# A change to a kernel

A Trainium2 kernel in raw Bass. Each change is traced through the code before it is run; then its result is given, and at the end why.

## The inputs

From the reference program:

~~~python
D_MODEL = 1024
BATCH = 1
SEQ = 256
DEPTH = 2
CTX_LEN = 256
GRID_W = 64
N_EVEN = (DEPTH + 1) // 2
N_ODD = DEPTH // 2
A_GROUPS = 4
A_GROUP_DIM = 128
A_WIDTH = A_GROUPS * A_GROUP_DIM
A_CHUNK = 128
B_HEADS = 4
B_HEAD_DIM = 128
B_WIDTH = B_HEADS * B_HEAD_DIM
B_CONV = 3
GDN_CHUNK = 64
AB_SPLITS = (A_WIDTH, 2 * A_WIDTH, 2 * A_WIDTH + 3 * B_WIDTH, 2 * A_WIDTH + 4 * B_WIDTH,
             2 * A_WIDTH + 4 * B_WIDTH + 2 * B_HEADS)
AB_IN = 2 * A_WIDTH + 4 * B_WIDTH + 4 * B_HEADS
AB_MIX = A_WIDTH + B_WIDTH
C_HEADS = 8
C_NOPE = 128
C_ROPE = 64
C_VDIM = 128
C_Q_LORA = 384
C_KV_LORA = 256
C_IN = C_Q_LORA + C_KV_LORA + C_ROPE
Q_BLOCK = 128
ROPE_THETA = 10000.0
D_FF = 2816
FFN_CONV = 3
EPS = 1e-6
DEPTH_2 = 1
HEAD_DIM = 64
MIX_WIDTH = D_MODEL
N_HEADS_A = (MIX_WIDTH // 2) // HEAD_DIM
N_HEADS_B = (MIX_WIDTH // 2) // HEAD_DIM
D_NOPE = HEAD_DIM
D_ROPE = HEAD_DIM // 2
KV_RANK = 2 * HEAD_DIM
V_DIM = HEAD_DIM
IDX_HEADS = 8
IDX_DIM = HEAD_DIM
TOPK_MAX = 256
def setup_inputs(seed=0):
    out = dict(first_inputs(seed))
    for name, value in second_inputs(seed + 1).items():
        if name != "x":
            out[name + "_2"] = value
    return out
def setup_inputs(seed=0):
    import zlib
    import numpy as np
    out = dict(_drawn_inputs(seed))
    spreads = {}
    factors = {'a_ln_g': 5.429,
     'a_ln_b': 7.828,
     'b_norm_g': 3.759,
     'mla_q_norm_g': 8.0,
     'mla_kv_norm_g': 4.925,
     'kv_norm_g_2': 8.0,
     'norm_cross_g_2': 8.0,
     'norm_mem_g_2': 8.0,
     'norm_mlp_g_2': 9.67,
     'norm_final_g_2': 7.434}
    for name, (base, spread) in spreads.items():
        noise = np.random.default_rng([zlib.crc32(name.encode()), seed]).standard_normal(out[name].shape)
        drawn = base * np.exp(spread * noise) if base else spread * noise
        out[name] = __import__('jax').numpy.asarray(drawn.astype(out[name].dtype))
    for name, factor in factors.items():
        out[name] = (out[name] * factor).astype(out[name].dtype)
    return out
~~~

## The kernel

This version passes the check below. Parts that the changes do not touch are left out, as marked.

~~~python
from contextlib import ExitStack
import concourse.bass as bass
from concourse import mybir
P = 128
D = 1024
KC = D // P
SEQ = 256
T2 = 2 * SEQ
D_FF = 2816
FC = D_FF // P
D_FF_2 = 4096
HEADS = 4
# ... lines 13 to 214 left out
def two_blocks_kernel(nc, x_in, mem_in, a_head, a_stream, w_stream, cols, gdn_tables, late_tables, ident, ws_t, bs_row, ln_rows, w_uk, w_uv, out):
# ... lines 216 to 219 left out
    with ctx:
# ... lines 221 to 378 left out
        def col(name, j=0):
            return C[:, COL_AT[name] + j:COL_AT[name] + j + 1]
        def gtab(name, j=0):
            return GTAB[:, GDN_AT[name] + j * P:GDN_AT[name] + (j + 1) * P]
        def ltab(name, j=0, w=SEQ):
            return LTAB[:, LATE_AT[name] + j * w:LATE_AT[name] + (j + 1) * w]
        def sem(name):
            return ctx.enter_context(nc.semaphore(name))
        cols_in, x_ready, gdn_in, ws_in, late_in, uk_in, mem_ready, out_done = map(
            sem, ("cols_in", "x_ready", "gdn_in", "ws_in", "late_in", "uk_in", "mem_ready", "out_done"))
        a_first = [sem(f"a_first{i}") for i in range(4)]
        w_landed = [sem(f"w_landed{i}") for i in range(4)]
        a_landed = [sem(f"a_landed{i}") for i in range(2)]
        w_high, w_low, pe_done, tile_out, a_used = map(sem, ("w_high_ready", "w_low_ready", "pe_done", "tile_out", "a_used"))
        cond_ready, mod_ready, init, m_sum, m_rows, m_done = map(
            sem, ("cond_ready", "mod_ready", "init", "m_sum", "m_rows", "m_done"))
        m_acc = [sem(f"m_acc_{engine}") for engine in ("gpsimd", "vector")]
        n_sq, n_early, n_ss, n_root, n_std, n_bc, n_xn, n_hi, n_lo = map(sem, ("n_sq", "n_early", "n_ss", "n_root", "n_std", "n_bc", "n_xn", "n_hi", "n_lo"))
        conv_mid, conv_done, silu_done, act_done, act_hi, act_lo = map(sem, ("conv_mid", "conv_done", "silu_done", "act_done", "act_hi", "act_lo"))
        dve_step, act_step = sem("dve_step"), sem("act_step")
        names = ("l2_sq l2_ss l2_root l2_std l2_bc l2_done g_rows g_in g_soft g_tr g_tok g_cs g_cum g_exp g_be gb_r gb_d gb_e gb_at gb_q gb_k "
                 "gv_t gv_vb gv_k lv_ct lv_m lv_m1 lv_x lv_tu uw_ready u_out w_out s_init on_sq on_ss on_root on_std on_bc on_n on_y on_hi y_b "
                 "vt_t vt_out ln_mean ln_sq ln_std ln_r ln_n ln_g ln_v sp_s sp_y sp_hi y_a").split()
        G = {n: sem(n) for n in names}
        sc_w, sc_v, sc_s, sc_state = ([sem(f"{n}{d}") for d in range(2)] for n in ("scan_w", "scan_v", "scan_s", "scan_state"))
        names = ("rp_m rp_d at_s at_m at_p at_n at_t at_pt at_o at_hi at_y ol_out ol_o ix_l ix_r ix_a am_ready we_t we_ready ct_t ct_out "
                 "ql_m ql_out").split()
        A = {n: sem(n) for n in names}
        class Layer:
            def __init__(self, name, heads, key_tiles, per_group, a0, e0, masked, scale):
                self.name, self.heads, self.kt, self.per, self.a0, self.e0 = name, heads, key_tiles, per_group, a0, e0
                self.n, self.masked, self.scale = 2 * heads, masked, scale
                self.groups = self.n // per_group
                self.banks = BK[0:2] if masked else [BK[0], BK[1], PL[0]]
                self.lag = per_group + (5 if name == "dsa" else 3)
                self.steps = self.n - per_group + self.lag + 1
        MLA = Layer("mla", 8, 4, 2, 0, 0, False, 192 ** -0.5)
        DSA = Layer("dsa", 8, 2, 4, 16, 8, True, 96 ** -0.5)
        DIL = Layer("dil", 8, 2, 4, 32, 12, True, 64 ** -0.5)
        CRS = Layer("cross", 4, 2, 2, 48, 16, False, 256 ** -0.5)
        LAT = slice(SEQ, T2)
        CTX = slice(0, SEQ)
        ROPE1 = [(MQ[:, 8 + i, :], T0["uq"] + 8 + i, "m") for i in range(4)] + [(KR[:, LAT], T0["in1"] + 5, "m")]
        ROPE2 = [(PJ[:, i, :], T0["in2"] + i, "32" if i in (4, 5, 7) else "64") for i in (10, 11, 12, 13, 8, 4, 5, 7, *range(14, 22))]
        SIDE = 16
        ROTATE_AT = {j: [r for r in (2 * j, 2 * j + 1) if r < len(ROPE2)] for j in range(SIDE)}
        INDEX_AT, TOP_AT, LATENT_AT = range(4, 8), range(8, 16), range(10, 14)
        def chunk_place(st, k, d):
            c = k if d == 0 else 3 - k
            return c, (c // 2) * 2 + d, 64 * (c % 2)
        def q_decayed(st, q):
            tl, d = q // 2, q % 2
            at = st * SEQ + tl * P
            return QG0[:, tl, :, :] if d == 0 else QKV[:, 0:HEADS, at:at + P]
        def squares(name, k):
            width = NORMS[NORM_I[name]][2]
            if name == "n1_1":
                return SQN[:, k, :]
            return TMP[:, k, :] if width == T2 else TMP[:, k, SEQ:T2]
        TURNS = [(3, 6), (13, 16)]
        LEVELS = [(lev, q) for lev in range(6) for q in range(4)]
        block = ctx.enter_context(nc.Block())
        @block.tensor
        def _(pe):
            mm = nc.tensor.matmul
            def mm3(out_, wh, wl, xh, xl, first, last):
                mm(out_, wh, xh, start=first, stop=False)
                mm(out_, wh, xl, start=False, stop=False)
                return mm(out_, wl, xh, start=False, stop=last)
            def weights(n, off=0):
                pe.wait_ge(w_low, n + 1 + off)
            def free_bank(t, off=0):
                pe.wait_ge(tile_out, t + 1 + off)
            def tile(n, t, x, width, off=0):
                weights(n, off)
                free_bank(t, off)
                for k in range(KC):
                    w = slice(k * P, (k + 1) * P)
                    last = mm3(PL[t % 2][:, 0:width], wh(n)[:, w], wl(n)[:, w], HH[:, k, x], HL[:, k, x], k == 0, k == KC - 1)
                last.then_inc(pe_done, 1)
# ... lines 459 to 470 stand in the diff
                            last = mm3(PL[(t + j) % 2][:, 0:width], wh(n + j)[:, w], wl(n + j)[:, w], HH[:, k, x], HL[:, k, x], k == 0, k == KC - 1)
                            if k == KC - 1:
                                last.then_inc(pe_done, 1)
            def mod_pair(h, acc, b, at, off=0):
                for s in range(2):
                    pe.wait_ge(m_acc[s], 1 - s + PAIR_OPS[s] * (h + 1 + off))
                for j in range(2):
                    for s in range(2):
                        c = 2 * (2 * h + j - at) + s + 4 * off
                        last = mm(BK[b][:, ds(c, 1)], acc[:, h % 2, s, j * P:(j + 1) * P], ONES[:, 0:1], start=True, stop=True)
                last.then_inc(m_done, 1)
            def norm_sum(name):
                _, nch, width = NORMS[NORM_I[name]]
                chunks = [0, *range(EARLY, nch)] if name in SUMMED else range(nch)
                for k in chunks:
                    if name in SUMMED and k == 0:
                        pe.wait_ge(n_early, (EARLY - 1) * (SUMMED.index(name) + 1))
                    else:
                        pe.wait_ge(n_sq, NORM_C0[name] + k + 1)
                    for t in range(width // P):
                        last = mm(SUMS[t][:, 0:1], squares(name, k)[:, t * P:(t + 1) * P], ONES[:, 0:1], start=(k == 0), stop=(k == nch - 1))
                last.then_inc(n_ss, 1)
            def norm_spread(name):
                pe.wait_ge(n_std, NORM_I[name] + 1)
                for t in range(NORMS[NORM_I[name]][2] // P):
                    last = mm(BK[0][:, t * P:(t + 1) * P], STD[:, 8 + t:9 + t].to_broadcast([P, P]), ID[:], start=True, stop=True)
                last.then_inc(n_bc, 1)
            def norm(name):
                norm_sum(name)
                norm_spread(name)
            pe.wait_ge(init, 1)
            pe.wait_ge(cond_ready, 1)
            for g in range(4):
                pe.wait_ge(a_first[g], 16)
                for k in range(KC):
                    at = COL_AT["cond"] + 2 * k
                    last = mm(MROWS[g][0:2, :], C[:, at:at + 2], A16[:, 4 * g + k // 2, k % 2 * 512:(k % 2 + 1) * 512], start=(k == 0), stop=(k == KC - 1))
                last.then_inc(m_sum, 1)
                if g == 0:
                    norm_sum("n1_0")
            pe.wait_ge(cols_in, 32)
            for m in range(A_FIRST):
                pe.wait_ge(m_rows, m // 4 + 1)
                nc.tensor.transpose(BK[1][:, 2 * m:2 * m + 2], MR[0:2, m // 4, m % 4 * P:(m % 4 + 1) * P], ID[0:2, 0:2]).then_inc(a_used, 1)
            norm_spread("n1_0")
            first_tiles("in0", "n1_0", slice(0, T2), T2)
            for s in (2, 3):
                tile(s, s, slice(0, T2), T2)
            mod_pair(0, ACC0, 5, 0)
            with pe.Fori(1, 5) as i:
                for s in range(4):
                    tile(s, s, slice(0, T2), T2, 4 * i)
                    if s % 2:
                        mod_pair((s - 3) // 2, ACC0, 5, 0, 2 * i)
            def lengths(j):
                pe.wait_ge(G["l2_sq"], j + 1)
                for t in range(4):
                    last = mm(BK[0][:, 8 * t + j:8 * t + j + 1], SQL[:, j % 4, t * P:(t + 1) * P], ONES[:, 0:1], start=True, stop=True)
                last.then_inc(G["l2_ss"], 1)
            for t in range(20, 24):
                tile(t, t, slice(0, T2), T2)
                if t % 2:
                    mod_pair((t - 3) // 2, ACC0, 5, 0)
                if t in (20, 22):
                    for j in range(2 * (t - 20), 2 * (t - 20) + 4):
                        lengths(j)
            tile(24, 24, slice(0, T2), T2)
            mod_pair(PAIRS_IN - 1, ACC0, 5, 0)
            pe.wait_ge(G["l2_std"], 1)
            for j in range(8):
                if j >= 4:
                    pe.wait_ge(G["l2_done"], j - 3)
                for t in range(4):
                    last = mm(BK[1 + j % 4][:, t * P:(t + 1) * P], L2[:, 1, 8 * t + j:8 * t + j + 1].to_broadcast([P, P]), ID[:], start=True, stop=True)
                last.then_inc(G["l2_bc"], 1)
            pe.wait_ge(G["g_soft"], 1)
            for t in range(4):
                last = nc.tensor.transpose(BK[0][:, 40 * t:40 * t + 40], GT[0:40, t * P:(t + 1) * P], ID[0:40, 0:40])
            last.then_inc(G["g_tr"], 1)
            pe.wait_ge(G["g_tok"], 1)
# ... lines 551 to 729 left out
            def down(layer, ah, al, width):
                name = f"dn{layer}"
                def one(m, i, per, first):
                    t = T0[name] + m
                    free_bank(t, per * i)
                    for k in range(FC):
                        n, w = B0[name] + 3 * m + k // 8, slice(k % 8 * P, (k % 8 + 1) * P)
                        if k % 8 == 0:
                            weights(n, 3 * per * i)
# ... lines 739 to 774 left out
            def chunks(name, per, xh, xl, ready):
                done = -1
                for m in range(dict((s, n) for s, _, n in STAGES)[name]):
                    t = T0[name] + m
                    free_bank(t)
                    for k in range(per):
                        n, w = B0[name] + (m * per + k) // 8, slice((m * per + k) % 8 * P, ((m * per + k) % 8 + 1) * P)
                        if n != done:
                            weights(n)
# ... lines 784 to 788 left out
            def moving(name, xh, xl, x0, some, toks, per_tile):
                for b in some:
                    n = B0[name] + b
                    weights(n)
                    first, final = b % per_tile == 0, b % per_tile == per_tile - 1
                    for tok in range(toks):
                        t = T0[name] + (b // per_tile) * toks + tok
                        if first:
                            free_bank(t)
# ... lines 798 to 951 left out
            def down2(i):
                for m in range(2):
                    t = T0["dn2"] + m
                    free_bank(t, 2 * i)
                    for k in range(32):
                        n, w = B0["dn2"] + 4 * m + k // 8, slice(k % 8 * P, (k % 8 + 1) * P)
                        if k % 8 == 0:
                            weights(n, 8 * i)
# ... lines 960 to 1131 left out
        def norm_dst(name, k, low):
            if name in NORM_OUT:
                return NORM_OUT[name][low][:, k, :]
            x = CTX if name == "mem" else LAT if NORMS[NORM_I[name]][2] == SEQ else slice(0, T2)
            return (HL if low else HH)[:, k, x]
# ... lines 1137 to 1139 left out
        def _(act):
            f = nc.scalar.activation
            steps = [0]
            def link(ins):
                steps[0] += 1
                ins.then_inc(act_step, 1)
                act.wait_ge(act_step, steps[0])
            def split(n, off=0):
                if n >= NBLK:
                    return
                act.wait_ge(w_landed[n % 4], 16 * (n // 4 + 1) + 4 * off)
                if n >= 2:
                    act.wait_ge(pe_done, DONE_BLOCK[slot_before(n)] + off)
                f(wh(n), RAW[:, n % 4, :], ACT.Copy).then_inc(w_high, 1)
            def done(t, off=0):
                act.wait_ge(pe_done, DONE_TILE[t] + off)
            def norm_start(name):
                i = NORM_I[name]
                f(SM[:, 32 + i:33 + i], col("one"), ACT.Sqrt)
                if NORM_S0[name]:
                    act.wait_ge(n_lo, NORM_S0[name])
                if i:
                    act.wait_ge(n_xn, NORM_C0[name])
            def square(name, k, ready):
                act.wait_ge(*ready)
                f(squares(name, k), norm_src(name, k), ACT.Square).then_inc(n_sq, 1)
            def norm_root(name):
                i = NORM_I[name]
                width = NORMS[i][2]
                features = {"cq": 384, "ckv": 256, "kv2": 128}.get(name, D)
                act.wait_ge(n_ss, i + 1)
                for t in range(width // P):
                    last = f(STD[:, t:t + 1], SUMS[t][:, 0:1], ACT.Sqrt, scale=1.0 / features, bias=col("eps"))
                last.then_inc(n_root, 1)
            def norm_high(name, some=None):
                _, nch, width = NORMS[NORM_I[name]]
                if name not in SPLIT:
                    return
                for k in some or range(nch):
                    act.wait_ge(n_xn, NORM_C0[name] + k + 1)
                    if name in MODULATED:
                        layer, part = MODULATED[name]
                        act.wait_ge(mod_ready, {"n1_0": 1, "n2_0": 2}.get(name, 3))
                        for x, s in streams(name):
                            last = f(norm_dst(name, k, 0)[:, x], TMP[:, k, x], ACT.Identity, bias=MOD[:, layer, part, k, s:s + 1])
                        last.then_inc(n_hi, 1)
                    else:
                        f(norm_dst(name, k, 0), TMP[:, k, 0:width], ACT.Copy).then_inc(n_hi, 1)
            def norm_end(name):
                norm_root(name)
                norm_high(name)
            def norm(name, ready):
                norm_start(name)
                for k in range(NORMS[NORM_I[name]][1]):
                    square(name, k, ready(k))
                norm_end(name)
            def residuals(name, per, then):
                norm_start(then)
                for m in range(KC):
                    if m:
                        square(then, m - 1, (tile_out, T0[name] + m + 2))
                    for k in range(per):
                        split(B0[name] + per * m + k + lead(name))
                square(then, KC - 1, (tile_out, T0[name] + KC + 2))
                norm_end(then)
            def conv_in(t, k, cv, taps, width, it=0, per=0):
                act.wait_ge(pe_done, DONE_TILE[t] + per * it)
                act.wait_ge(conv_done, cv + k + 1 + per * it)
                n = width // SEQ
                f(XP[:, k % 2, 0:n, 1:SEQ + 1], PL[t % 2][:, 0:width].rearrange("p (s t) -> p s t", s=n), ACT.Copy)
                f(C1[:, k % 2, 0:width], PL[t % 2][:, 0:width], ACT.Identity, scale=C[:, ds(taps + 3 * k + 1 + 3 * per * it, 1)]).then_inc(tile_out, 1)
            act.dma_start(C[:], cols).then_inc(cols_in, 16)
            act.dma_start(ID[:], ident).then_inc(cols_in, 16)
            act.wait_ge(cols_in, 32)
            cond = C[:, COL_AT["cond"]:COL_AT["cond"] + 16]
            f(cond, cond, ACT.Silu).then_inc(cond_ready, 1)
            norm_start("n1_0")
            for k in range(KC):
                square("n1_0", k, (x_ready, 16))
            norm_root("n1_0")
            for g in range(4):
                act.wait_ge(m_sum, g + 1)
                f(MR[0:2, g, :], MROWS[g][0:2, :], ACT.Copy).then_inc(m_rows, 1)
            for j in range(2):
                f(SM[:, j:j + 1], col("one"), ACT.Copy).then_inc(tile_out, 1)
            split(0)
            norm_high("n1_0")
            split(1)
            with act.Fori(0, 2) as i:
                for s in range(4):
                    split(s + 2, 4 * i)
                    done(s, 4 * i)
                    f(UVF[:, ds(s * T2 + 4 * T2 * i, T2)], PL[s % 2][:], ACT.Gelu).then_inc(tile_out, 1)
            with act.Fori(0, 3) as i:
                for s in range(4):
                    split(8 + s + 2, 4 * i)
                    conv_in(8 + s, s, 0, COL_AT["bconv"], T2, i, 4)
                    act.wait_ge(conv_done, s + 3 + 4 * i)
                    f(QKVF[:, ds(s * T2 + 4 * T2 * i, T2)], C1[:, s % 2, :], ACT.Silu).then_inc(silu_done, 1)
            act.wait_ge(silu_done, 12)
            for t in range(20, 24):
                split(t + 2)
                if t in (20, 22):
                    for j in range(2 * (t - 20), 2 * (t - 20) + 4):
                        if j >= 4:
                            act.wait_ge(G["l2_ss"], j - 3)
                        f(SQL[:, j % 4, :], QKV[:, j, :], ACT.Square).then_inc(G["l2_sq"], 1)
                done(t)
                f(GATE[:, t - 20, :], PL[t % 2][:], ACT.Silu).then_inc(tile_out, 1)
            act.wait_ge(G["l2_ss"], 8)
            f(L2[:, 0, :], BK[0][:, 0:32], ACT.Sqrt, bias=col("eps")).then_inc(G["l2_root"], 1)
            split(26)
            done(24)
            act.wait_ge(G["g_rows"], 1)
            f(GA[0:8, :], PL[0][0:8, :], ACT.Identity, bias=C[0:8, COL_AT["dt_bias"]:COL_AT["dt_bias"] + 1])
            link(f(GT[32:40, :], PL[0][32:40, :], ACT.Sigmoid))
            f(SM[:, 2:3], col("one"), ACT.Copy).then_inc(tile_out, 1)
            link(f(GB[0:8, :], GA[0:8, :], ACT.Abs))
            link(f(GB[0:8, :], GB[0:8, :], ACT.Exp, scale=-1.0))
            f(SM[0:8, 4:5], C[0:8, COL_AT["a_log"]:COL_AT["a_log"] + 1], ACT.Exp)
            f(GB[0:8, :], GB[0:8, :], ACT.Ln, bias=C[0:8, COL_AT["one"]:COL_AT["one"] + 1]).then_inc(G["g_in"], 1)
            def values(st, k):
                for tl, at in enumerate(TURNS[st]):
                    if k - at in (1, 2):
                        y, d = 2 * st + tl, k - at - 1
                        act.wait_ge(G["gv_t"], y + 1)
                        for h in range(HEADS):
                            last = f(VB[:, 2 * tl + d, h, :], PL[0][:, h * P:(h + 1) * P], ACT.Identity, scale=GTOK[:, y, 32 + 4 * d + h:33 + 4 * d + h])
                        last.then_inc(G["gv_vb"], 1)
            def spatial_gate(k):
                if k in (10, 12):
                    for t in (k - 10, k - 9):
                        act.wait_ge(G["vt_t"], t + 1)
                        f(UV[:, 4:8, t * P:(t + 1) * P], PL[t % 2][:].rearrange("p (a b) -> p a b", a=4), ACT.Copy, accum_out=SM[:, 50 + t:51 + t]).then_inc(G["vt_out"], 1)
                if k in (14, 15):
                    act.wait_ge(G["ln_mean"], 1)
                    for t in (2 * k - 28, 2 * k - 27):
                        if t:
                            act.wait_ge(G["ln_sq"], t)
                        f(STD[:].rearrange("p (a b) -> p a b", a=4), UV[:, 4:8, t * P:(t + 1) * P], ACT.Square, bias=SM[:, 54 + t:55 + t], accum_out=SM[:, 58 + t:59 + t]).then_inc(G["ln_sq"], 1)
                if k == 16:
                    act.wait_ge(G["ln_sq"], 4)
                    f(SM[:, 58:62], SM[:, 58:62], ACT.Sqrt, scale=1.0 / 512, bias=col("eps")).then_inc(G["ln_std"], 1)
            def out_squares(st):
                f(ONQ[:], QKV[:, 8:12, st * SEQ:(st + 1) * SEQ], ACT.Square).then_inc(G["on_sq"], 1)
            def out_root(st):
                act.wait_ge(G["on_ss"], st + 1)
                f(SM[:, 64:72], PL[0][:, 0:8], ACT.Sqrt, scale=1.0 / P, bias=col("eps")).then_inc(G["on_root"], 1)
            def first_outputs(k):
                if k == 4:
                    out_squares(0)
                if k == 7:
                    out_root(0)
            act.wait_ge(G["g_cum"], 1)
            f(EG[:], GC[:, :, :, 0:4], ACT.Exp).then_inc(G["g_exp"], 1)
            act.wait_ge(G["g_cum"], 2)
            f(EK[:], EK[:], ACT.Exp).then_inc(G["g_exp"], 1)
            for st in range(2):
                for q in range(4):
                    z = 4 * st + q
                    act.wait_ge(G["gb_r"], z + 1)
                    if z >= 2:
                        act.wait_ge(G["gb_at"], z - 1)
                        act.wait_ge(G["gb_q"], z - 1)
                    f(ER[:, z % 2, :, :], ROWS[q % 2][0][:].rearrange("p (a b) -> p a b", a=HEADS), ACT.Exp).then_inc(G["gb_e"], 1)
                    act.wait_ge(G["gb_d"], z + 1)
                    f(DT[:, z % 2, :, :], DT[:, z % 2, :, :], ACT.Exp).then_inc(G["gb_e"], 1)
                for k in range(4, 24):
                    act.wait_ge(G["lv_m"], 24 * st + k + 1)
                    if k >= 6:
                        act.wait_ge(G["lv_x"], 20 * st + k - 5)
# ... lines 1311 to 1327 left out
            def up(layer, ah, width):
# ... lines 1329 to 1331 left out
                def more(s, i):
                    split(B0[name] + s + lead(name), 4 * i)
# ... lines 1334 to 1362 left out
            def project(name, evac, loops=2):
                with act.Fori(0, loops) as i:
                    for s in range(4):
                        split(B0[name] + s + lead(name), 4 * i)
# ... lines 1367 to 1374 left out
            split(B0["in1"] + 2)
            for m, o in enumerate([CQ[:, 0, :], CQ[:, 1, :], CQ[:, 2, :], CKV[:, 0, :], CKV[:, 1, :], KR[:]]):
                split(B0["in1"] + m + lead("in1"))
# ... lines 1378 to 1381 left out
            def walk(name, place_of, beside=None):
                nb, nt = next((b, t) for s, b, t in STAGES if s == name)
                events = [(DONE_BLOCK[B0[name] + b], 0, b) for b in range(nb)] + [(DONE_TILE[T0[name] + t], 1, t) for t in range(nt)]
                for _, is_tile, j in sorted(events):
# ... lines 1386 to 1391 left out
                    else:
                        split(B0[name] + j + lead(name))
# ... lines 1394 to 1439 left out
            for m in (20, 21):
                split(B0["in2"] + m + lead("in2"))
# ... lines 1442 to 1445 left out
            for j in range(SIDE):
                if j < 8:
                    split(B0["xk"] + j + lead("xk"))
                    done(T0["xk"] + j)
                    f(KCR[:, j, :], PL[(T0["xk"] + j) % 2][:, 0:SEQ], ACT.Copy).then_inc(tile_out, 1)
                else:
                    split(B0["xv"] + j - 8 + lead("xv"))
# ... lines 1453 to 1477 left out
            with act.Fori(0, 8) as i:
                for s in range(4):
                    split(B0["up2"] + s + lead("up2"), 4 * i)
# ... lines 1481 to 1487 left out
        @block.vector
        def _(dve):
            v = nc.vector
            steps = [0]
            def link(ins):
                steps[0] += 1
                ins.then_inc(dve_step, 1)
                dve.wait_ge(dve_step, steps[0])
            def low(n, off=0):
                if n >= NBLK:
                    return
                dve.wait_ge(w_high, n + 1 + off)
                v.tensor_tensor(wl(n), RAW[:, n % 4, :], wh(n), ALU.subtract).then_inc(w_low, 1)
            def modulation(b, first, n, at=0):
                bias = C[:, COL_AT["ada_b"] + first:COL_AT["ada_b"] + first + n].unsqueeze(2).to_broadcast([P, n, 2])
                o = MODF[:, 2 * first:2 * (first + n)].rearrange("p (m s) -> p m s", s=2)
                return v.tensor_tensor(o, BK[b][:, 2 * at:2 * (at + n)].rearrange("p (m s) -> p m s", s=2), bias, ALU.add)
            def gains(layer, which):
                at = COL_AT["norm1" if which == 0 else "norm2"] + KC * layer
                g = C[:, at:at + KC].unsqueeze(2).to_broadcast([P, KC, 2])
                return v.scalar_tensor_tensor(GM[:, layer, which, :, :], MOD[:, layer, 3 * which + 1, :, :], 1.0, g, ALU.add, ALU.mult)
            def norm_factor(name):
                i = NORM_I[name]
                nt = NORMS[i][2] // P
                dve.wait_ge(n_root, i + 1)
                v.reciprocal(STD[:, 8:8 + nt], STD[:, 0:nt]).then_inc(n_std, 1)
            def norm(name):
                i = NORM_I[name]
                _, nch, width = NORMS[i]
                if name != "n1_0":
                    norm_factor(name)
                dve.wait_ge(n_bc, i + 1)
                layer, part = MODULATED.get(name, (0, 0))
                def low_part(k):
                    dve.wait_ge(n_hi, NORM_S0[name] + k + 1)
                    if name in MODULATED:
                        for x, s in streams(name):
                            last = v.scalar_tensor_tensor(norm_dst(name, k, 1)[:, x], TMP[:, k, x], MOD[:, layer, part, k, s:s + 1], norm_dst(name, k, 0)[:, x],
                                                          ALU.add, ALU.subtract)
                    else:
                        last = v.tensor_tensor(norm_dst(name, k, 1), TMP[:, k, 0:width], norm_dst(name, k, 0), ALU.subtract)
                    last.then_inc(n_lo, 1)
                for k in range(nch):
                    src = norm_src(name, k)
                    o = TMP[:, k, 0:width] if name in SPLIT else src
                    if name in MODULATED:
                        for x, s in streams(name):
                            ins = v.scalar_tensor_tensor(o[:, x], src[:, x], GM[:, layer, part // 3, k, s:s + 1], BK[0][:, x], ALU.mult, ALU.mult)
                    else:
                        gain = {"cq": "mla_q", "ckv": "mla_kv"}.get(name, name)
                        ins = v.scalar_tensor_tensor(o, src, col(gain, k), BK[0][:, 0:width], ALU.mult, ALU.mult)
                    ins.then_inc(n_xn, 1)
                    if name in SPLIT and k:
                        low_part(k - 1)
                if name in SPLIT:
                    low_part(nch - 1)
            def conv(t, k, cv, taps, width, it=0, per=0):
                n = width // SEQ
                o = C1[:, k % 2, 0:width].rearrange("p (s t) -> p s t", s=n)
                dve.wait_ge(tile_out, t + 3 + per * it)
                v.scalar_tensor_tensor(o, XP[:, k % 2, 0:n, 0:SEQ], C[:, ds(taps + 3 * k + 3 * per * it, 1)], o, ALU.mult, ALU.add).then_inc(conv_mid, 1)
                dve.wait_ge(conv_mid, cv + k + 1 + per * it)
                v.scalar_tensor_tensor(o, XP[:, k % 2, 0:n, 2:SEQ + 2], C[:, ds(taps + 3 * k + 2 + 3 * per * it, 1)], o, ALU.mult, ALU.add).then_inc(conv_done, 1)
            def add(name, m, gate, width, it=0, per=0):
                t = T0[name] + m
                blocks = DONE_TILE[T0[name] + 1] - DONE_TILE[T0[name]]
                dve.wait_ge(pe_done, DONE_TILE[t] + blocks * per * it)
                for x, s in ([(CTX, 0), (LAT, 1)] if width == T2 else [(LAT, 1)]):
                    o = XF[:, ds(m * T2 + x.start + per * T2 * it, SEQ)]
                    y = PL[t % 2][:, x if width == T2 else CTX]
                    if gate is None:
                        last = v.tensor_tensor(o, o, y, ALU.add)
                    else:
                        g = MODF[:, ds((gate * KC + m) * 2 + s + 2 * per * it, 1)]
                        last = v.scalar_tensor_tensor(o, y, g, o, ALU.mult, ALU.add)
                last.then_inc(tile_out, 1)
            norm_factor("n1_0")
            dve.wait_ge(cond_ready, 1)
            dve.wait_ge(a_used, A_FIRST)
            link(modulation(1, 0, A_FIRST))
# ... lines 1568 to 1575 stand in the diff
                    dve.wait_ge(m_done, h + 1 + off)
                dve.wait_ge(a_landed[half], 16 * (h + 1) + 16 * off)
                o = acc[:, h % 2, 1, :]
                for k in range(4):
                    n = 4 * half + k
                    if k == 3:
                        dve.wait_ge(m_acc[0], PAIR_OPS[0] * h + (2, 5)[half] + PAIR_OPS[0] * off)
                    w, at = AR[:, half, k * 256:(k + 1) * 256], COL_AT["cond"] + 2 * n + 1
                    if n == 0:
                        ins = v.tensor_scalar(o, w, C[:, at:at + 1], None, ALU.mult)
                    else:
                        dve.wait_ge(m_acc[1], KC * h + n + KC * off)
                        ins = v.scalar_tensor_tensor(o, w, C[:, at:at + 1], o, ALU.mult, ALU.add)
                    ins.then_inc(m_acc[1], 1)
            with dve.Fori(0, 2) as i:
                for s in range(4):
                    low(s + 2, 4 * i)
                    mod_half(s, ACC0, 2 * i)
            with dve.Fori(0, 3) as i:
                for s in range(4):
                    low(8 + s + 2, 4 * i)
                    conv(8 + s, s, 0, COL_AT["bconv"], T2, i, 4)
                    mod_half(8 + s, ACC0, 2 * i)
            for t in range(20, 25):
                low(t + 2)
                if t < 2 * PAIRS_IN:
                    mod_half(t, ACC0)
            dve.wait_ge(G["l2_root"], 1)
            v.reciprocal(L2[:, 1, :], L2[:, 0, :]).then_inc(G["l2_std"], 1)
            dve.wait_ge(m_done, 2 + PAIRS_IN)
            link(modulation(5, A_FIRST, 2 * PAIRS_IN))
            gains(0, 1).then_inc(mod_ready, 1)
            v.memset(GT[:], 0.0).then_inc(G["g_rows"], 1)
            for j in range(8):
                dve.wait_ge(G["l2_bc"], j + 1)
                factor = BK[1 + j % 4][:]
                if j < 4:
                    ins = v.scalar_tensor_tensor(QKV[:, j, :], QKV[:, j, :], P ** -0.5, factor, ALU.mult, ALU.mult)
                else:
                    ins = v.tensor_tensor(QKV[:, j, :], QKV[:, j, :], factor, ALU.mult)
                ins.then_inc(G["l2_done"], 1)
            dve.wait_ge(G["g_in"], 1)
            link(v.scalar_tensor_tensor(GA[0:8, :], GA[0:8, :], 0.0, GB[0:8, :], ALU.max, ALU.add))
            v.tensor_scalar(GT[0:8, :], GA[0:8, :], SM[0:8, 4:5], -1.0, ALU.mult, ALU.mult).then_inc(G["g_soft"], 1)
            dve.wait_ge(G["g_tr"], 1)
            v.tensor_copy(GTOK[:], BK[0][:, 0:160].rearrange("p (t r) -> p t r", t=4)).then_inc(G["g_tok"], 1)
            dve.wait_ge(G["g_cs"], 1)
            v.tensor_copy(GC[:], BK[5][:, 0:64].rearrange("p (t d r) -> p t d r", t=4, d=2)).then_inc(G["g_cum"], 1)
            dve.wait_ge(G["g_cum"], 1)
            v.tensor_tensor(EK[:], GC[:, :, :, 4:8], GC[:, :, :, 0:4], ALU.subtract).then_inc(G["g_cum"], 1)
            dve.wait_ge(G["g_exp"], 1)
            link(v.tensor_tensor(BE[:], EG[:], GTOK[:, :, 32:40].rearrange("p t (d h) -> p t d h", d=2), ALU.mult))
            dve.wait_ge(G["g_exp"], 2)
            dve.wait_ge(gdn_in, 16)
            def keys(st, k):
                for tl, at in enumerate(TURNS[st]):
                    if k - at in (1, 2):
                        y = 2 * st + tl
                        dve.wait_ge(G["gv_t"], y + 1)
                        for d in range(2):
                            o, factor = ((KBG, BE), (KD, EK))[k - at - 1]
                            last = v.tensor_tensor(o[:, 2 * tl + d, :, :], PL[1][:].rearrange("p (a b) -> p a b", a=HEADS),
                                                   factor[:, y, d, :].unsqueeze(2).to_broadcast([P, HEADS, P]), ALU.mult)
                        last.then_inc(G["gv_k"], 1)
            def spatial_gate(k):
                if k == 13:
                    dve.wait_ge(G["vt_out"], 4)
                    v.tensor_scalar(SM[:, 54:58], SM[:, 50:54], -1.0 / 512, None, ALU.mult).then_inc(G["ln_mean"], 1)
                if k == 17:
                    dve.wait_ge(G["ln_std"], 1)
                    v.reciprocal(SM[:, 58:62], SM[:, 58:62]).then_inc(G["ln_r"], 1)
                    dve.wait_ge(G["ln_r"], 1)
                    dve.wait_ge(ws_in, 48)
                if 18 <= k < 22:
                    t = k - 18
                    x = UV[:, 4:8, t * P:(t + 1) * P]
                    v.tensor_scalar(x, x, SM[:, 54 + t:55 + t], SM[:, 58 + t:59 + t], ALU.add, ALU.mult).then_inc(G["ln_n"], 1)
                    dve.wait_ge(G["ln_n"], t + 1)
                    v.tensor_tensor(x, x, LNR[:, 0, :, :], ALU.mult).then_inc(G["ln_g"], 1)
                if k >= 24:
# ... lines 1656 to 1752 left out
            def project(name, width=None, gate=None, loops=2):
                with dve.Fori(0, loops) as i:
                    for s in range(4):
                        if width:
                            add(name, s, gate, width, i, 4)
                        low(B0[name] + s + lead(name), 4 * i)
            def up(layer, ah, al, width):
# ... lines 1760 to 1762 left out
                def more(s, i):
                    low(B0[name] + s + lead(name), 4 * i)
# ... lines 1765 to 1799 left out
            def down(layer, width):
                name = f"dn{layer}"
                if layer == 0:
                    for m in range(KC):
# ... lines 1804 to 1808 left out
                        low(B0[name] + 3 * m + lead(name))
                        low(B0[name] + 3 * m + 1 + lead(name))
                        add(name, m, 5, width)
                        low(B0[name] + 3 * m + 2 + lead(name))
# ... lines 1813 to 1816 left out
                with dve.Fori(0, 2) as i:
                    for m in range(4):
                        for k in range(3):
                            low(B0[name] + 3 * m + k + lead(name), 12 * i)
                        add(name, m, 11, width, i, 4)
            def rest(name):
                for b in range(next(n for s, n, _ in STAGES if s == name)):
                    low(B0[name] + b + lead(name))
# ... lines 1825 to 1832 left out
            low(B0["in1"] + 2)
# ... lines 1834 to 1883 left out
            low(B0["in2"] + 20 + lead("in2"))
            low(B0["in2"] + 21 + lead("in2"))
# ... lines 1886 to 1888 left out
            for j in range(SIDE):
                low((B0["xk"] + j if j < 8 else B0["xv"] + j - 8) + lead("xk"))
# ... lines 1891 to 1925 left out
            with dve.Fori(0, 8) as i:
                for s in range(4):
                    low(B0["up2"] + s + lead("up2"), 4 * i)
# ... lines 1929 to 1935 left out
            with dve.Fori(0, 3) as i:
                for m in range(2):
                    for k in range(4):
                        low(B0["dn2"] + 4 * m + k + lead("dn2"), 8 * i)
                    add("dn2", m, None, SEQ, i, 2)
            for m in (6, 7):
                for k in range(4):
                    low(B0["dn2"] + 4 * m + k + lead("dn2"))
# ... lines 1944 to 1957 left out
~~~

## The check

Each version is built for the chip and then run in the instruction-level simulator with its race detector on. The run must end, and the outputs must be finite and agree with the reference within bounds. A version can fail by a data race, a semaphore race, a deadlock, NaN or inf, wrong values, a read of memory that it has not written, or a refusal by the build. The simulator fills memory that was never written with NaN and refuses most reads of bytes that still belong to an earlier tile.

## Change 1, to the kernel above

~~~diff
--- before.py
+++ after.py
@@ -459,12 +459,12 @@
             def first_tiles(name, norm_name, x, width):
                 n, t = B0[name], T0[name]
                 behind = 3 if lead(name) == 2 else 1
-                for j in range(2):
-                    weights(n + j)
-                    free_bank(t + j)
                 for step in range(KC + behind):
                     for j, k in ((0, step), (1, step - behind)):
                         if 0 <= k < KC:
+                            if k == 0:
+                                weights(n + j)
+                                free_bank(t + j)
                             if j == 0:
                                 pe.wait_ge(n_lo, NORM_S0[norm_name] + k + 1)
                             w = slice(k * P, (k + 1) * P)
@@ -1568,8 +1568,8 @@
             gains(0, 0).then_inc(mod_ready, 1)
             dve.wait_ge(mod_ready, 1)
             low(0)
+            low(1)
             norm("n1_0")
-            low(1)
             def mod_half(j, acc, off=0):
                 h, half = j // 2, j % 2
                 if half == 0:
~~~

### Trace

1. Hunk by hunk.
 - PE, `first_tiles`: the opening `for j in range(2)` with `weights(n + j)` and `free_bank(t + j)` is removed. Both waits reappear inside the step loop under `if k == 0`. They concern semaphores `w_low` and `tile_out`, and banks `PL[0]` and `PL[1]`.
 - DVE: `low(1)` moves from after `norm("n1_0")` to before it. It touches `w_high`, `w_low`, `RAW[:, 1, :]`, `wh(1)` and `wl(1)`.
 - The ACT block has no hunk.

2. Does PE still wait before each first use? For `in0`, n = 0 and t = 0, as the later `tile(2, 2, ...)` call confirms. At step 0, j = 0 and k = 0, so `weights(0)` waits for `w_low` >= 1 and `free_bank(0)` for `tile_out` >= 1; then `n_lo` >= 1 (offset `NORM_S0`) is met before the first matmul. For j = 1, k = step - behind reaches 0 at step = behind (1 or 3), where `weights(1)` waits for `w_low` >= 2 and `free_bank(1)` for `tile_out` >= 2. Middle trip, step 5: both k are nonzero or already past their wait, and both thresholds hold on this queue. Last trip, step KC + behind - 1: only j = 1, k = 7 runs. No matmul on `PL[1]` or `wl(1)` precedes its wait, and semaphore values only grow here, so the PE hunk keeps its protection.

3. Is `tile_out` >= 2 met in time? ACT runs `for j in range(2)` with `f(SM[:, j:j + 1], col("one"), ACT.Copy).then_inc(tile_out, 1)` before `split(0)`. That gives 2 before any tile, so this wait closes.

4. Is `low(1)` legal in its new place as to data? Its operands are the same, on the same engine, and its guard is `dve.wait_ge(w_high, n + 1 + off)`, which for n = 1 is `w_high` >= 2. The data is safe once that wait passes. The remaining question is who brings `w_high` to 2, and when.

5. Producers of `w_high`: the printed increment is in ACT's `split`, `f(wh(n), RAW[:, n % 4, :], ACT.Copy).then_inc(w_high, 1)`. ACT's order is `split(0)`, `norm_high("n1_0")`, `split(1)`. After `split(0)` the value is 1, which meets DVE's `low(0)`. The value 2 needs `split(1)`, which stands behind the whole of `norm_high("n1_0")`.

6. Does `norm_high("n1_0")` really wait, or return at once? It returns only when `name not in SPLIT`. PE's `first_tiles("in0", "n1_0", ...)` waits on `n_lo`, and DVE's norm increments `n_lo` only in `low_part`, called under `if name in SPLIT`. So `n1_0` belongs to `SPLIT`, since the unchanged kernel gets past that wait. The loop then runs `act.wait_ge(n_xn, NORM_C0[name] + k + 1)` for eight chunks. `n1_0` has norm index 0, so for k = 0 this asks for `n_xn` >= 1.

7. Producer of `n_xn`: DVE's `norm`, by `ins.then_inc(n_xn, 1)` after each chunk. The first such call on DVE is `norm("n1_0")`; before it stand only `norm_factor`, `modulation`, `gains`, `low(0)` and now `low(1)`. None of those increments `n_xn`.

8. Run the queues after the change. ACT: `split(0)` sets `w_high` = 1, then it blocks at `n_xn` >= 1. DVE: `low(0)` passes and sets `w_low` = 1, then `low(1)` blocks at `w_high` >= 2. ACT cannot reach `split(1)` until DVE enters `norm("n1_0")`, and DVE cannot enter it until ACT runs `split(1)`. Each engine's own instruction stream is sequential and they meet only through semaphores, as the Trainium skill's architecture page states, so neither can pass its wait.

9. Does the old order confirm this? Before the change DVE ran `norm("n1_0")` first: `n_xn` rose, ACT wrote the high parts, `n_hi` let `low_part` finish, ACT reached `split(1)`, and `low(1)` followed. The move reverses one side of that handshake while ACT's side stays. PE stalls as a consequence at step 0, on `n_lo`, with `w_low` = 1.

10. Weighing: the PE hunk's delayed waits guard each first use. The DVE move makes a cycle ACT `norm_high` -> DVE `norm` -> DVE `low(1)` -> ACT `split(1)` -> ACT `norm_high`. It depends on no timing and comes before the first projection tile, so the forecast is a deadlock on every schedule.

Verdict before the run: it deadlocks (chance of passing: 2 in 100).

### Result

The version deadlocked.

~~~text
DeadlockException: Deadlock detected!
simulate(): machine quiescent with 41 timeline(s) still parked — deadlock:
  core 0 I-13477: parked on SemWait { wait: SyncWait { sync_type: semaphore, id: 130, ant_name: Some("m_acc_vector"), wait_mode: sem_ge_reg, wait_value: None, wait_reg: Some("SP_tmp_6660") }, receive_overhead_ns: 0 }
  core 0 I-268: parked on SemWait { wait: SyncWait { sync_type: semaphore, id: 139, ant_name: Some("n_lo"), wait_mode: sem_ge_imm, wait_value: Some(1), wait_reg: None }, receive_overhead_ns: 29 }
  core 0 I-7085: parked on SemWait { wait: SyncWait { sync_type: semaphore, id: 116, ant_name: Some("a_landed0"), wait_mode: sem_ge_reg, wait_value: None, wait_reg: Some("Pool_tmp_7081") }, receive_overhead_ns: 8 }
  core 0 I-7495: parked on SemWait { wait: SyncWait { sync_type: semaphore, id: 137, ant_name: Some("n_xn"), wait_mode: sem_ge_imm, wait_value: Some(1), wait_reg: None }, receive_overhead_ns: 4 }
  core 0 I-9981: parked on SemWait { wait: SyncW
~~~

## Trying a fix

Step 8 found this cycle. The message shows I-7495 parked on `n_xn` >= 1, which is ACT's wait in `norm_high("n1_0")`, and I-268 on `n_lo` >= 1, PE's wait; the text is cut before any `w_high` line. ACT must run `split(1)` before that wait.

~~~diff
--- before.py
+++ after.py
@@ -1224,6 +1224,6 @@
                 f(SM[:, j:j + 1], col("one"), ACT.Copy).then_inc(tile_out, 1)
             split(0)
+            split(1)
             norm_high("n1_0")
-            split(1)
             with act.Fori(0, 2) as i:
                 for s in range(4):
~~~

`split(1)` needs only `w_landed[1]` >= 16, since its `pe_done` wait starts at n = 2. It raises `w_high` to 2, so `low(1)` passes, DVE enters the norm and ACT gets `n_xn`. Counts do not change, and PE keeps `n_lo` and `w_low` waits before each first use. The remaining risk is in left-out lines: a load of block 1 gated on the norm, or storage shared with `wh(1)` or `wl(1)`. Both look unlikely. Chance of passing: 88 in 100.

The patched version passed the check.

The pass confirms that raising `w_high` to 2 before `norm_high("n1_0")` lets both queues run on in the simulator; the patched version was not run on a chip. The patch cures the fault and keeps both hunks of the change. It gives up the old ACT order: the norm's high parts now queue behind `split(1)` and its wait on `w_landed[1]`. The forecast's view of storage and loads in left-out lines was a guess, and the run met no fault there. The PE hunk was not tested alone.

## Why change 1 failed

The rule that decides the case is in the code's waits: a wait may not stand ahead of work that the increment meeting it itself depends on. The Trainium skill's architecture page gives the ground, as each engine has its own instruction stream and synchronizes through semaphores. Before the change `low(1)` stood after `norm("n1_0")`, which protected ACT's order. A chip would hang too (not run), since the skill's debugging page lists unsatisfiable semaphore waits as a cause.

The trace in hindsight. The forecast of a deadlock was right. Step 8 decided it, with steps 5 to 7 supplying the producers of `w_high` and `n_xn`, and these steps hold. The result confirms the ACT wait of step 6 and the PE stall of step 9. Step 6 inferred that `n1_0` is in `SPLIT`, whose definition is left out; the parked `n_xn` wait settles it. Step 2 took n = 0 and t = 0 for `in0` from later calls, since those tables are left out. The patched version keeps the moved PE waits, and its pass supports step 2 in the simulator.

To carry over. When a wait is moved earlier on one engine's queue, find the increment that meets it on the other engine and check whether any wait ahead of that increment needs work now placed behind the moved wait.
